# A change to a kernel

A Trainium2 kernel in Tile. Each change is traced through the code before it is run; then its result is given, and at the end why.

## The inputs

From the reference program:

~~~python
D_MODEL = 1024
BATCH = 1
SEQ = 512
DEPTH = 2
N_HEADS = 16
HEAD_DIM = D_MODEL // N_HEADS
N_MIXERS = 2
GRID_W = 64
NA_ROWS = 8
NA_COLS = 16
DIL_GROUPS = ((128, 1), (512, 4), (2048, 16))
N_GROUPS = len(DIL_GROUPS)
BAND_BLOCK = 128
D_FF = -(-8 * D_MODEL // (3 * 256)) * 256
RMS_EPS = 1e-6
NEG_INF = -1e30
N_A_LAYERS = (DEPTH + 1) // 2
N_B_LAYERS = DEPTH // 2
kernel_name = "hybrid_natten_dilated_encoder"
_drawn_inputs = setup_inputs
def setup_inputs(seed: int = 0) -> dict:
    key = jax.random.key(seed)
    ks = jax.random.split(key, 14)
    d = D_MODEL
    def w(k, shape, fan_in):
        return jax.random.normal(k, shape, jnp.float32) * fan_in ** -0.5
    def gain(k):
        return 1.0 + 0.02 * jax.random.normal(k, (DEPTH, d), jnp.float32)
    return {
        "x": jax.random.normal(ks[0], (BATCH, SEQ, d), jnp.float32),
        "norm_mix_pre": gain(ks[1]),
        "norm_mix_post": gain(ks[2]),
        "norm_ffn_pre": gain(ks[3]),
        "norm_ffn_post": gain(ks[4]),
        "na_w_qkv": w(ks[5], (N_A_LAYERS, d, 3 * d), d),
        "na_w_o": w(ks[6], (N_A_LAYERS, d, d), d),
        "na_rpb": 0.5 * jax.random.normal(ks[7], (N_A_LAYERS, N_HEADS, 2 * NA_ROWS - 1, 2 * NA_COLS - 1), jnp.float32),
        "dil_w_qkv": w(ks[8], (N_B_LAYERS, d, N_GROUPS * 3 * d), d),
        "dil_w_o": w(ks[9], (N_B_LAYERS, d, d), d),
        "ffn_w_gate": w(ks[10], (DEPTH, d, D_FF), d),
        "ffn_w_up": w(ks[11], (DEPTH, d, D_FF), d),
        "ffn_w_down": w(ks[12], (DEPTH, D_FF, d), D_FF),
    }
def setup_inputs(seed=0):
    import zlib
    import numpy as np
    out = dict(_drawn_inputs(seed))
    spreads = {}
    factors = {'norm_ffn_post': 3.418}
    for name, (base, spread) in spreads.items():
        noise = np.random.default_rng([zlib.crc32(name.encode()), seed]).standard_normal(out[name].shape)
        drawn = base * np.exp(spread * noise) if base else spread * noise
        out[name] = __import__('jax').numpy.asarray(drawn.astype(out[name].dtype))
    for name, factor in factors.items():
        out[name] = (out[name] * factor).astype(out[name].dtype)
    return out
~~~

## The kernel

This version passes the check below.

~~~python
from contextlib import ExitStack
import numpy as np
import concourse.bass as bass
import concourse.tile as tile
from concourse import mybir
from concourse._compat import with_exitstack
from concourse.masks import make_identity
F32 = mybir.dt.float32
F32R = mybir.dt.float32r
AF = mybir.ActivationFunctionType
ALU = mybir.AluOpType
P = 128
SEQ = 512
D = 1024
KD = D // P
NT = SEQ // P
HEADS = 16
HD = 64
PAIRS = HEADS // 2
FT = 22
COLS = 64
ROWS = 8
EPS = 1e-6
NEG = -1e30
BIG = 3.0e38
SLOPES = [float(np.float32(2.0) ** np.float32(-8.0 * (h + 1) / HEADS)) for h in range(HEADS)]
@with_exitstack
def encoder_kernel(ctx: ExitStack, tc: tile.TileContext, a: dict, out: bass.AP):
    nc = tc.nc
    act, dve, pool, pe = nc.scalar, nc.vector, nc.gpsimd, nc.tensor
    cpool = ctx.enter_context(tc.tile_pool(name="cpool", bufs=1))
    wpool = ctx.enter_context(tc.tile_pool(name="wpool", bufs=5))
    spool = ctx.enter_context(tc.tile_pool(name="spool", bufs=1))
    psum = ctx.enter_context(tc.tile_pool(name="psum", bufs=8, space=bass.MemoryType.PSUM))
    dpool = ctx.enter_context(tc.tile_pool(name="dpool", bufs=1, space=bass.MemoryType.DRAM))
    ident = cpool.tile([P, P], F32, name="ident")
    make_identity(nc, ident)
    mhalf = cpool.tile([P, 1], F32, name="mhalf")
    dve.memset(mhalf, -0.5)
    xh = cpool.tile([P, KD, 64 + SEQ], F32R, name="xh")
    xl = cpool.tile([P, KD, 64 + SEQ], F32R, name="xl")
    spill = [dpool.tile([NT, P, D], F32, name=f"spill{i}") for i in range(3)]
    def bank(name):
        return psum.tile([P, 512], F32, tag="b", name=name)
    def big(ep, name):
        return ep.tile([P, D], F32, tag="big", name=name, bufs=4)
    def small(name, n=1):
        return spool.tile([P, n], F32, tag=f"small{n}", name=name, bufs=16)
    def unit(src, name):
        raw = wpool.tile([P, D], F32, tag="raw", name=f"r_{name}", bufs=3)
        nc.sync.dma_start(raw, src)
        h = wpool.tile([P, D], F32R, tag="wh", name=f"h_{name}")
        l = wpool.tile([P, D], F32R, tag="wl", name=f"l_{name}")
        act.activation(h, raw, AF.Copy)
        dve.tensor_sub(l, raw, h.bitcast(F32))
        return h, l
    def mm3(o, s, m, start, stop):
        pe.matmul(o, s[0], m[1], start=start, stop=False, skip_group_check=True)
        pe.matmul(o, s[1], m[0], start=False, stop=False, skip_group_check=True)
        pe.matmul(o, s[0], m[0], start=False, stop=stop, skip_group_check=True)
    def both(hl, *ix):
        return hl[0][ix], hl[1][ix]
    X = (xh, xl)
    ALL = slice(None)
    def proj_T(o, u, t0, t1, first=64):
        for k in range(KD):
            mm3(o[:, t0:t1], both(u, ALL, slice(k * P, (k + 1) * P)),
                both(X, ALL, k, slice(first + t0, first + t1)), k == 0, k == KD - 1)
    def gain(ep, row, name):
        g = ep.tile([P, D], F32, tag="gain", name=name, bufs=2)
        nc.gpsimd.dma_start(g, bass.AP(tensor=row.tensor, offset=row.offset, ap=[[0, P], [1, D]]))
        return g
    def rstd_of(m0, m1, name):
        v = small(f"v_{name}")
        if m1 is None:
            dve.tensor_scalar(v, m0, EPS, None, op0=ALU.add)
        else:
            dve.tensor_scalar(v, m0, m1, EPS, op0=ALU.add, op1=ALU.add)
        r = small(f"rs_{name}")
        pool.tensor_tensor(r, v, mhalf, op=ALU.pow)
        return r
    def prenorm(ep, x, g, t, name, wrap=False):
        h = big(ep, f"hn_{name}")
        m = small(f"m_{name}")
        act.activation(h, x, AF.Square, scale=1.0 / 32.0, accum_out=m)
        r = rstd_of(m, None, name)
        dve.scalar_tensor_tensor(h, x, r, g, op0=ALU.mult, op1=ALU.mult)
        for hf in range(2):
            p = bank(f"tr_{name}_{hf}")
            for k in range(4):
                pe.transpose(p[:, k * P:(k + 1) * P], h[:, (4 * hf + k) * P:(4 * hf + k + 1) * P], ident)
            p3 = p.rearrange("p (k t) -> p k t", k=4)
            dst = (ALL, slice(4 * hf, 4 * hf + 4), slice(64 + t * P, 64 + (t + 1) * P))
            act.activation(xh[dst], p3, AF.Copy)
            dve.tensor_sub(xl[dst], p3, xh[dst].bitcast(F32))
            if wrap:
                ks = slice(4 * hf, 4 * hf + 4)
                act.activation(xh[:, ks, 0:64], xh[:, ks, SEQ:].bitcast(F32), AF.Copy)
                pool.tensor_copy(xl[:, ks, 0:64], xl[:, ks, SEQ:].bitcast(F32))
    def postnorm(ep, y, g, x, name):
        sq = big(ep, f"ysq_{name}")
        m0, m1 = small(f"ym0_{name}"), small(f"ym1_{name}")
        act.activation(sq[:, :512], y[0], AF.Square, scale=1.0 / 32.0, accum_out=m0)
        act.activation(sq[:, 512:], y[1], AF.Square, scale=1.0 / 32.0, accum_out=m1)
        r = rstd_of(m0, m1, "y" + name)
        for hf in range(2):
            s = slice(hf * 512, hf * 512 + 512)
            dve.scalar_tensor_tensor(sq[:, s], y[hf], r, g[:, s], op0=ALU.mult, op1=ALU.mult)
        dve.tensor_add(x, x, sq)
    def v_quarter(units, name, apool):
        u = [unit(units[kk], f"{name}{kk}") for kk in range(2)]
        vt = apool.tile([P, NT, 256], F32, tag="v", name=f"v_{name}", bufs=4)
        for t2 in range(2):
            p = bank(f"vp_{name}_{t2}")
            for tt in range(2):
                t = 2 * t2 + tt
                for k in range(KD):
                    mm3(p[:, tt * 256:(tt + 1) * 256], both(X, ALL, k, slice(64 + t * P, 64 + (t + 1) * P)),
                        both(u[k // 4], ALL, slice((k % 4) * 256, (k % 4 + 1) * 256)),
                        k == 0, k == KD - 1)
            act.activation(vt[:, 2 * t2:2 * t2 + 2, :], p.rearrange("p (t c) -> p t c", t=2), AF.Copy)
        return vt
    def proj_unit(src, name, first=64):
        u = unit(src, name)
        p = bank(f"pp_{name}")
        proj_T(p, u, 0, SEQ, first)
        return p
    def split_q(apool, p, name):
        q = apool.tile([P, 2, SEQ], F32R, tag="qk", name=f"qs_{name}", bufs=6)
        act.activation(q[0:64, 0], p[0:64], AF.Copy, scale=0.125)
        act.activation(q[64:128, 1], p[64:128], AF.Copy, scale=0.125)
        dve.scalar_tensor_tensor(q[64:128, 0], p[0:64], 0.125, q[0:64, 0].bitcast(F32),
                                 op0=ALU.mult, op1=ALU.subtract)
        dve.scalar_tensor_tensor(q[0:64, 1], p[64:128], 0.125, q[64:128, 1].bitcast(F32),
                                 op0=ALU.mult, op1=ALU.subtract)
        return q
    def split_k(apool, p, name):
        k = apool.tile([P, 2, SEQ], F32R, tag="qk", name=f"kd_{name}", bufs=6)
        kl = apool.tile([P, SEQ], F32R, tag="kl", name=f"kl_{name}", bufs=2)
        act.activation(k[0:64, 0], p[0:64], AF.Copy)
        act.activation(k[64:128, 1], p[64:128], AF.Copy)
        dve.tensor_copy(k[64:128, 0], p[0:64])
        dve.tensor_copy(k[0:64, 1], p[64:128])
        dve.tensor_sub(kl[0:64], p[0:64], k[0:64, 0].bitcast(F32))
        dve.tensor_sub(kl[64:128], p[64:128], k[64:128, 1].bitcast(F32))
        return k, kl
    def score3(o, q, kd, kl, hd, qs, ks):
        r = slice(64 * hd, 64 * hd + 64)
        pe.matmul(o, q[(ALL, hd) + qs], kd[(ALL, hd) + ks], start=True, stop=False)
        pe.matmul(o, q[(r, hd) + qs], kl[(r,) + ks], start=False, stop=True)
    def out_proj(ep, w, ots, layer, src):
        y = [bank(f"yo{layer}_{t}") for t in range(NT)]
        g1 = gain(ep, a["g_mix_post"][layer], f"gmq{layer}")
        g2 = gain(ep, a["g_ffn_pre"][layer], f"gfn{layer}")
        for kk in range(4):
            u = unit(w[0, kk], f"wo0{kk}_{layer}")
            for k2 in range(2):
                k = 2 * kk + k2
                for t in range(NT):
                    mm3(y[t], ots(k, t), both(u, ALL, slice(k2 * 512, k2 * 512 + 512)), k == 0, k == KD - 1)
        us = [unit(w[1, kk], f"wo1{kk}_{layer}") for kk in range(4)]
        for t in range(NT):
            y1 = bank(f"yo1_{t}_{layer}")
            for k in range(KD):
                mm3(y1, ots(k, t), both(us[k // 2], ALL, slice((k % 2) * 512, (k % 2) * 512 + 512)),
                    k == 0, k == KD - 1)
            x = big(ep, f"xo{layer}_{t}")
            nc.gpsimd.dma_start(x, src[t])
            postnorm(ep, (y[t], y1), g1, x, f"o{layer}_{t}")
            nc.gpsimd.dma_start(spill[2 * layer][t], x)
            prenorm(ep, x, g2, t, f"o{layer}_{t}")
    def ffn(ep, layer, apool):
        wg, wu, wd = a["wg"], a["wu"], a["wd"]
        hid = []
        def finish(f, pg, pu):
            s = ep.tile([P, 512], F32, tag="silu", name=f"s_{layer}_{f}", bufs=2)
            act.activation(s, pg, AF.Silu)
            dve.tensor_mul(s, s, pu)
            hh = apool.tile([P, 2, SEQ], F32R, tag="hid", name=f"hid_{layer}_{f}", bufs=FT)
            act.activation(hh[:, 0], s, AF.Copy)
            dve.tensor_sub(hh[:, 1], s, hh[:, 0].bitcast(F32))
            hid.append(hh)
        u, b = {}, {}
        for f in range(2):
            u[f, 0] = unit(wg[layer, f], f"g{layer}_{f}")
            u[f, 1] = unit(wu[layer, f], f"u{layer}_{f}")
            b[f, 0], b[f, 1] = bank(f"pg{layer}_{f}"), bank(f"pu{layer}_{f}")
        for hf in range(2):
            for f in range(2):
                for i in range(2):
                    proj_T(b[f, i], u[f, i], hf * 256, hf * 256 + 256)
        for f in range(2):
            finish(f, b[f, 0], b[f, 1])
        for f in range(2, FT):
            pg = proj_unit(wg[layer, f], f"g{layer}_{f}")
            pu = proj_unit(wu[layer, f], f"u{layer}_{f}")
            finish(f, pg, pu)
        y = [[bank(f"yd{layer}_{t}_{hf}") for hf in range(2)] for t in range(NT)]
        gp = gain(ep, a["g_ffn_post"][layer], f"gfp{layer}")
        if layer == 0:
            gn = gain(ep, a["g_mix_pre"][1], "gmp1")
        tail = 4
        def dmm(t, f, ud):
            for hf in range(2):
                mm3(y[t][hf], (hid[f][:, 0, t * P:(t + 1) * P], hid[f][:, 1, t * P:(t + 1) * P]),
                    both(ud, ALL, slice(hf * 512, hf * 512 + 512)), f == 0, f == FT - 1)
        for f in range(FT - tail):
            ud = unit(wd[layer, f], f"d{layer}_{f}")
            for t in range(NT):
                dmm(t, f, ud)
        uds = [unit(wd[layer, f], f"d{layer}_{f}") for f in range(FT - tail, FT)]
        for t in range(NT):
            for f in range(FT - tail, FT):
                dmm(t, f, uds[f - FT + tail])
            x = big(ep, f"xd{layer}_{t}")
            nc.gpsimd.dma_start(x, spill[2 * layer][t])
            postnorm(ep, y[t], gp, x, f"d{layer}_{t}")
            if layer == 1:
                nc.sync.dma_start(out[t], x)
            else:
                nc.gpsimd.dma_start(spill[1][t], x)
                prenorm(ep, x, gn, t, f"n{layer}_{t}")
    with tc.tile_pool(name="ep0", bufs=1) as ep:
        g0 = gain(ep, a["g_mix_pre"][0], "gmp0")
        for t in range(NT):
            x0 = big(ep, f"x0_{t}")
            nc.sync.dma_start(x0, a["x_cols"][t])
            prenorm(ep, x0, g0, t, f"a{t}", wrap=t == NT - 1)
    ropool = tc.tile_pool(name="rp0", bufs=1, side="right")
    rp = ropool.__enter__()
    rv = rp.tile([P, KD, 2, SEQ], F32R, name="ot0")
    with ExitStack() as l0:
        ap0 = l0.enter_context(tc.tile_pool(name="ap0", bufs=1))
        vq = [v_quarter(a["na_v"][qd], f"n{qd}", ap0) for qd in range(4)]
        pts = []
        for i in range(3):
            pt = ap0.tile([P, 1024], F32, name=f"pt0_{i}")
            dve.memset(pt[:, 448:576], 0.0)
            pts.append(pt)
        n_pt = 0
        for j in range(PAIRS):
            q = split_q(ap0, proj_unit(a["na_qk"][j], f"nq{j}", 0), f"n{j}")
            kd, kl = split_k(ap0, proj_unit(a["na_qk"][8 + j], f"nk{j}"), f"n{j}")
            o = bank(f"o0_{j}")
            for hd in range(2):
                h = 2 * j + hd
                bt = ap0.tile([P, 384], F32, tag="bias", name=f"b0_{h}", bufs=3)
                nc.gpsimd.dma_start(bt, a["na_bias"][h])
                pt = pts[n_pt % 3]
                n_pt += 1
                pr = [ap0.tile([P, 512], F32, tag="p", name=f"p0_{h}_{i}", bufs=4) for i in range(2)]
                mn = small(f"mn0_{h}", 4)
                sm = small(f"sm0_{h}", 4)
                rc = small(f"rc0_{h}", 4)
                sb = [bank(f"s0_{h}_{i}") for i in range(2)]
                kw = kd[:, hd].rearrange("p (b t) -> p b t", b=4)[:, 0:4:3, :]
                kwl = kl[64 * hd:64 * hd + 64].rearrange("p (b t) -> p b t", b=4)[:, 0:4:3, :]
                pe.matmul(sb[0][:, 0:256], q[:, hd, 0:P], kw, start=True, stop=False)
                pe.matmul(sb[0][:, 0:256], q[64 * hd:64 * hd + 64, hd, 0:P], kwl, start=False, stop=True)
                for i in range(3):
                    dst = sb[(i + 1) // 2][:, ((i + 1) % 2) * 256:((i + 1) % 2) * 256 + 256]
                    score3(dst, q, kd, kl, hd, (slice(P + P * i, 2 * P + P * i),), (slice(P * i, P * i + 256),))
                for e in range(2):
                    r = slice(64 * e, 64 * e + 64)
                    dve.tensor_tensor_reduce(pr[0][r, 0:128], sb[0][r, 128 - 128 * e:256 - 128 * e], bt[r, 256:384],
                                             -1.0, BIG, ALU.add, ALU.min, mn[r, 0:1])
                views = [pr[0][:, 0:128], pr[0][:, 128:384], pr[1][:, 0:256], pr[1][:, 256:512]]
                for i in range(3):
                    src = sb[(i + 1) // 2][:, ((i + 1) % 2) * 256:((i + 1) % 2) * 256 + 256]
                    dve.tensor_tensor_reduce(views[i + 1], src, bt[:, 0:256], -1.0, BIG, ALU.add, ALU.min,
                                             mn[:, i + 1:i + 2])
                for i in range(4):
                    act.activation(views[i], views[i], AF.Exp, bias=mn[:, i:i + 1], scale=-1.0,
                                   accum_out=sm[:, i:i + 1])
                dve.reciprocal(rc, sm)
                for i in range(4):
                    pool.tensor_scalar(views[i], views[i], rc[:, i:i + 1], 1.0, op0=ALU.mult, op1=ALU.mult)
                ta, tb = bank(f"ta0_{h}"), bank(f"tb0_{h}")
                eT = views[0]
                pe.transpose(ta[:, 0:128], views[1][:, 128:256], ident)
                pe.transpose(ta[:, 128:256], views[2][:, 0:128], ident)
                pe.transpose(ta[:, 320:448], views[1][:, 0:128], ident)
                pe.transpose(ta[:, 256:320], eT[64:128, :], ident[64:128, 64:128])
                pe.transpose(tb[:, 0:128], views[3][:, 128:256], ident)
                pe.transpose(tb[:, 128:192], eT[0:64, :], ident[0:64, 0:64])
                pe.transpose(tb[:, 192:320], views[2][:, 128:256], ident)
                pe.transpose(tb[:, 320:448], views[3][:, 0:128], ident)
                act.activation(pt[:, 0:448], ta[:, 0:448], AF.Copy)
                dve.tensor_copy(pt[:, 576:1024], tb[:, 0:448])
                ro = slice(64 * hd, 64 * hd + 64)
                vv = vq[j // 2]
                c = (h % 4) * 64
                for n, (kt, q0, p0) in enumerate(((0, 0, 256), (3, 256, 512), (1, 64, 0), (2, 192, 768))):
                    pe.matmul(o[ro, q0:q0 + 256], vv[:, kt, c:c + 64], pt[:, p0:p0 + 256],
                              start=n == 0, stop=n == 3, skip_group_check=True)
            o4 = o.rearrange("p (m r i) -> p m r i", r=4, i=ROWS)
            rh, rl = (rv[:, j, i].rearrange("p (r m i) -> p m r i", r=4, i=ROWS) for i in range(2))
            act.activation(rh, o4, AF.Copy)
            dve.tensor_sub(rl, o4, rh.bitcast(F32))
    epool = tc.tile_pool(name="ep1", bufs=1)
    ep = epool.__enter__()
    def ots(k, t):
        return tuple(rv[:, k, i, t * P:(t + 1) * P] for i in range(2))
    out_proj(ep, a["na_o"], ots, 0, a["x_cls"])
    ropool.__exit__(None, None, None)
    with tc.tile_pool(name="fp0", bufs=1, side="right") as fp:
        ffn(ep, 0, fp)
    epool.__exit__(None, None, None)
    ropool = tc.tile_pool(name="rp1", bufs=1, side="right")
    rp = ropool.__enter__()
    rv1 = rp.tile([P, KD, 2, SEQ], F32R, name="ot1")
    with ExitStack() as l1:
        ap1 = l1.enter_context(tc.tile_pool(name="ap1", bufs=1))
        dist = ap1.tile([P, 1152], F32, name="dist")
        nc.gpsimd.dma_start(dist, a["dist"])
        for qd in range(4):
            vg = [v_quarter(a["dil_v"][g, qd], f"d{g}_{qd}", ap1) for g in range(3)]
            for j in (2 * qd, 2 * qd + 1):
                q0 = split_q(ap1, proj_unit(a["dil_qk"][0, 0, j], f"dq0_{j}"), f"d{j}")
                kd, kl = split_k(ap1, proj_unit(a["dil_qk"][0, 1, j], f"dk0_{j}"), f"d{j}")
                qf, kf = [], []
                for g in (1, 2):
                    t_ = ap1.tile([P, 2, SEQ], F32, tag="qk", name=f"qk{g}_{j}", bufs=6)
                    act.activation(t_[:, 0], proj_unit(a["dil_qk"][g, 0, j], f"dq{g}_{j}"), AF.Copy, scale=0.125)
                    dve.tensor_copy(t_[:, 1], proj_unit(a["dil_qk"][g, 1, j], f"dk{g}_{j}"))
                    qf.append(t_[:, 0])
                    kf.append(t_[:, 1])
                o = bank(f"o1_{j}")
                bts = []
                for hd in range(2):
                    bt = ap1.tile([P, 1152], F32, tag="bias1", name=f"b1_{2 * j + hd}", bufs=2)
                    pool.tensor_scalar(bt, dist, SLOPES[2 * j + hd], 1.0, op0=ALU.mult, op1=ALU.mult)
                    bts.append(bt)
                for hf in range(2):
                    for hd in range(2):
                        h = 2 * j + hd
                        bt = bts[hd]
                        rw = slice(64 * hd, 64 * hd + 64)
                        pt = ap1.tile([P, 6, 2, P], F32, tag="pt", name=f"pt1_{h}_{hf}", bufs=3)
                        for c2 in range(2):
                            c = 2 * hf + c2
                            cs = slice(c * P, (c + 1) * P)
                            nm = f"{h}_{c}"
                            s1, s2 = bank(f"s1_{nm}"), bank(f"s2_{nm}")
                            score3(s1, q0, kd, kl, hd, (cs,), (ALL,))
                            for g in range(2):
                                pe.matmul(s2[:, g * P:(g + 1) * P], qf[g][rw, cs], kf[g][rw, cs],
                                          start=True, stop=True)
                            x = ap1.tile([P, 768], F32, tag="p", name=f"p1_{nm}", bufs=3)
                            ma, mb, sm, rc = (small(f"{n}_{nm}") for n in ("ma", "mb", "sm", "rc"))
                            dve.tensor_tensor_reduce(x[:, :512], s1, bt[:, (3 - c) * P:(7 - c) * P], -1.0, BIG,
                                                     ALU.add, ALU.min, ma)
                            dve.tensor_tensor_reduce(x[:, 512:], s2[:, :256], bt[:, 896:], -1.0, ma,
                                                     ALU.add, ALU.min, mb)
                            act.activation(x, x, AF.Exp, bias=mb, scale=-1.0, accum_out=sm)
                            dve.reciprocal(rc, sm)
                            pool.tensor_scalar(x, x, rc, 1.0, op0=ALU.mult, op1=ALU.mult)
                            ta, tb = bank(f"ta1_{nm}"), bank(f"tb1_{nm}")
                            for k in range(4):
                                pe.transpose(ta[:, k * P:(k + 1) * P], x[:, k * P:(k + 1) * P], ident)
                            for k in range(2):
                                pe.transpose(tb[:, k * P:(k + 1) * P], x[:, (4 + k) * P:(5 + k) * P], ident)
                            act.activation(pt[:, 0:4, c2, :], ta.rearrange("p (k t) -> p k t", k=4), AF.Copy)
                            dve.tensor_copy(pt[:, 4:6, c2, :], tb[:, :256].rearrange("p (k t) -> p k t", k=2))
                        c0 = (h % 4) * 64
                        for k in range(4):
                            pe.matmul(o[rw, hf * 256:hf * 256 + 256], vg[0][:, k, c0:c0 + 64], pt[:, k],
                                      start=hf == 0 and k == 0, stop=False, skip_group_check=True)
                        for c2 in range(2):
                            c = 2 * hf + c2
                            for g in (1, 2):
                                pe.matmul(o[rw, c * P:(c + 1) * P], vg[g][:, c, c0:c0 + 64], pt[:, 3 + g, c2],
                                          start=False, stop=hf == 1 and c2 == 1 and g == 2, skip_group_check=True)
                act.activation(rv1[:, j, 0], o, AF.Copy)
                dve.tensor_sub(rv1[:, j, 1], o, rv1[:, j, 0].bitcast(F32))
    epool = tc.tile_pool(name="ep2", bufs=1)
    ep = epool.__enter__()
    def ots1(k, t):
        return tuple(rv1[:, k, i, t * P:(t + 1) * P] for i in range(2))
    out_proj(ep, a["dil_o"], ots1, 1, spill[1])
    ropool.__exit__(None, None, None)
    with tc.tile_pool(name="fp1", bufs=1, side="right") as fp:
        ffn(ep, 1, fp)
    epool.__exit__(None, None, None)
def _blocks(w, cols):
    n = w.shape[1] // cols
    return w.reshape(KD, P, n, cols).transpose(2, 1, 0, 3).reshape(n, P, KD * cols)
def _v_units(w):
    return w.reshape(2, 4, P, 4, 256).transpose(3, 0, 2, 1, 4).reshape(4, 2, P, D)
def _o_units(w):
    return w.reshape(4, 2, P, 2, 512).transpose(3, 0, 2, 1, 4).reshape(2, 4, P, D)
def _na_bias(rpb):
    pad = np.concatenate([rpb, np.full((HEADS, 15, 1), NEG, rpb.dtype)], axis=2)
    cq, i = np.divmod(np.arange(P), ROWS)
    cc, r = np.divmod(np.arange(256), ROWS)
    ri = r[None] - i[:, None] + 7
    rel = cc[None] - cq[:, None]
    inner = pad[:, ri, np.where((rel >= 0) & (rel < 16), rel + 7, 31)]
    cc, r = np.divmod(np.arange(P), ROWS)
    ri = r[None] - i[:, None] + 7
    edge = pad[:, ri, cc[None] - (cq % 8)[:, None] + np.where(cq < 8, 7, 15)[:, None]]
    return np.concatenate([inner, edge], axis=2)
def _dist():
    m, i = np.divmod(np.arange(P), ROWS)
    d = 64 * (i[:, None] - i[None]) + 4 * (m[:, None] - m[None])
    blocks = []
    for e in range(7):
        s = np.abs(d + 3 - e)
        blocks.append(np.where(s <= 64, -s, NEG))
    s = np.abs(d)
    blocks.append(np.where(s <= 256, -s, NEG))
    blocks.append(np.where(s % 16 == 0, -s, NEG))
    return np.concatenate(blocks, axis=1).astype(np.float32)
def kernel(x, norm_mix_pre, norm_mix_post, norm_ffn_pre, norm_ffn_post, na_w_qkv, na_w_o, na_rpb,
           dil_w_qkv, dil_w_o, ffn_w_gate, ffn_w_up, ffn_w_down):
    import concourse.bacc as bacc
    from concourse.bass_utils import run_bass_kernel_spmd
    x = np.asarray(x)[0]
    na_w, dil_w = np.asarray(na_w_qkv)[0], np.asarray(dil_w_qkv)[0]
    dq = dil_w.reshape(D, 3, 3, D)
    arrays = {
        "x_cols": x.reshape(ROWS, COLS, D).transpose(1, 0, 2).reshape(NT, P, D),
        "x_cls": x.reshape(ROWS, 16, 4, D).transpose(2, 1, 0, 3).reshape(NT, P, D),
        "g_mix_pre": norm_mix_pre,
        "g_mix_post": norm_mix_post,
        "g_ffn_pre": norm_ffn_pre,
        "g_ffn_post": norm_ffn_post,
        "na_qk": _blocks(na_w[:, :2 * D], P),
        "na_v": _v_units(na_w[:, 2 * D:]),
        "na_o": _o_units(np.asarray(na_w_o)[0]),
        "na_bias": _na_bias(np.asarray(na_rpb)[0]),
        "dil_qk": np.stack([np.stack([_blocks(dq[:, g, i], P) for i in range(2)]) for g in range(3)]),
        "dil_v": np.stack([_v_units(dq[:, g, 2]) for g in range(3)]),
        "dil_o": _o_units(np.asarray(dil_w_o)[0]),
        "dist": _dist(),
        "wg": np.stack([_blocks(w, P) for w in np.asarray(ffn_w_gate)]),
        "wu": np.stack([_blocks(w, P) for w in np.asarray(ffn_w_up)]),
        "wd": np.asarray(ffn_w_down).reshape(2, FT, P, D),
    }
    arrays = {n: np.ascontiguousarray(v) for n, v in arrays.items()}
    nc = bacc.Bacc("TRN2", target_bir_lowering=False, num_devices=1)
    aps = {n: nc.dram_tensor(n, v.shape, mybir.dt.from_np(v.dtype), kind="ExternalInput").ap()
           for n, v in arrays.items()}
    out = nc.dram_tensor("out", (NT, P, D), F32, kind="ExternalOutput").ap()
    with tile.TileContext(nc) as tc:
        encoder_kernel(tc, aps, out)
    r = run_bass_kernel_spmd(nc, [arrays], core_ids=[0])
    y = r.results[0]["out"]
    return np.ascontiguousarray(y.reshape(4, 16, ROWS, D).transpose(2, 1, 0, 3).reshape(1, SEQ, D))
~~~

## The check

Each version is built for the chip and then run in the instruction-level simulator with its race detector on. The run must end, and the outputs must be finite and agree with the reference within bounds. A version can fail by a data race, a semaphore race, a deadlock, NaN or inf, wrong values, a read of memory that it has not written, or a refusal by the build. The simulator fills memory that was never written with NaN and refuses most reads of bytes that still belong to an earlier tile. Tile gives a tile its slot at its first write; tiles of one tag take their slots in the order in which the code first writes them, while other ready work may be reordered; a deadlock over slots is found when the kernel is built.

## Change 1, to the kernel above

~~~diff
--- before.py
+++ after.py
@@ -23,6 +23,7 @@
 EPS = 1e-6
 NEG = -1e30
 BIG = 3.0e38
+BANKS = {"pp": 2, "s": 3, "t": 2, "o": 1}
 SLOPES = [float(np.float32(2.0) ** np.float32(-8.0 * (h + 1) / HEADS)) for h in range(HEADS)]
 @with_exitstack
 def encoder_kernel(ctx: ExitStack, tc: tile.TileContext, a: dict, out: bass.AP):
@@ -30,8 +31,8 @@
     act, dve, pool, pe = nc.scalar, nc.vector, nc.gpsimd, nc.tensor
     cpool = ctx.enter_context(tc.tile_pool(name="cpool", bufs=1))
     wpool = ctx.enter_context(tc.tile_pool(name="wpool", bufs=5))
+    psum = ctx.enter_context(tc.tile_pool(name="psum", bufs=1, space=bass.MemoryType.PSUM))
     spool = ctx.enter_context(tc.tile_pool(name="spool", bufs=1))
-    psum = ctx.enter_context(tc.tile_pool(name="psum", bufs=8, space=bass.MemoryType.PSUM))
     dpool = ctx.enter_context(tc.tile_pool(name="dpool", bufs=1, space=bass.MemoryType.DRAM))
     ident = cpool.tile([P, P], F32, name="ident")
     make_identity(nc, ident)
@@ -40,17 +41,17 @@
     xh = cpool.tile([P, KD, 64 + SEQ], F32R, name="xh")
     xl = cpool.tile([P, KD, 64 + SEQ], F32R, name="xl")
     spill = [dpool.tile([NT, P, D], F32, name=f"spill{i}") for i in range(3)]
-    def bank(name):
-        return psum.tile([P, 512], F32, tag="b", name=name)
+    def bank(use, name):
+        return psum.tile([P, 512], F32, tag=use, name=name, bufs=BANKS[use])
     def big(ep, name):
         return ep.tile([P, D], F32, tag="big", name=name, bufs=4)
     def small(name, n=1):
         return spool.tile([P, n], F32, tag=f"small{n}", name=name, bufs=16)
-    def unit(src, name):
+    def unit(src, name, hl=wpool):
         raw = wpool.tile([P, D], F32, tag="raw", name=f"r_{name}", bufs=3)
         nc.sync.dma_start(raw, src)
-        h = wpool.tile([P, D], F32R, tag="wh", name=f"h_{name}")
-        l = wpool.tile([P, D], F32R, tag="wl", name=f"l_{name}")
+        h = hl.tile([P, D], F32R, tag="wh", name=f"h_{name}")
+        l = hl.tile([P, D], F32R, tag="wl", name=f"l_{name}")
         act.activation(h, raw, AF.Copy)
         dve.tensor_sub(l, raw, h.bitcast(F32))
         return h, l
@@ -86,7 +87,7 @@
         r = rstd_of(m, None, name)
         dve.scalar_tensor_tensor(h, x, r, g, op0=ALU.mult, op1=ALU.mult)
         for hf in range(2):
-            p = bank(f"tr_{name}_{hf}")
+            p = bank("t", f"tr_{name}_{hf}")
             for k in range(4):
                 pe.transpose(p[:, k * P:(k + 1) * P], h[:, (4 * hf + k) * P:(4 * hf + k + 1) * P], ident)
             p3 = p.rearrange("p (k t) -> p k t", k=4)
@@ -111,7 +112,7 @@
         u = [unit(units[kk], f"{name}{kk}") for kk in range(2)]
         vt = apool.tile([P, NT, 256], F32, tag="v", name=f"v_{name}", bufs=4)
         for t2 in range(2):
-            p = bank(f"vp_{name}_{t2}")
+            p = bank("pp", f"vp_{name}_{t2}")
             for tt in range(2):
                 t = 2 * t2 + tt
                 for k in range(KD):
@@ -120,9 +121,9 @@
                         k == 0, k == KD - 1)
             act.activation(vt[:, 2 * t2:2 * t2 + 2, :], p.rearrange("p (t c) -> p t c", t=2), AF.Copy)
         return vt
-    def proj_unit(src, name, first=64):
+    def proj_unit(src, name, first=64, use="pp"):
         u = unit(src, name)
-        p = bank(f"pp_{name}")
+        p = bank(use, f"pp_{name}")
         proj_T(p, u, 0, SEQ, first)
         return p
     def split_q(apool, p, name):
@@ -149,26 +150,20 @@
         pe.matmul(o, q[(ALL, hd) + qs], kd[(ALL, hd) + ks], start=True, stop=False)
         pe.matmul(o, q[(r, hd) + qs], kl[(r,) + ks], start=False, stop=True)
     def out_proj(ep, w, ots, layer, src):
-        y = [bank(f"yo{layer}_{t}") for t in range(NT)]
         g1 = gain(ep, a["g_mix_post"][layer], f"gmq{layer}")
         g2 = gain(ep, a["g_ffn_pre"][layer], f"gfn{layer}")
-        for kk in range(4):
-            u = unit(w[0, kk], f"wo0{kk}_{layer}")
-            for k2 in range(2):
-                k = 2 * kk + k2
-                for t in range(NT):
-                    mm3(y[t], ots(k, t), both(u, ALL, slice(k2 * 512, k2 * 512 + 512)), k == 0, k == KD - 1)
-        us = [unit(w[1, kk], f"wo1{kk}_{layer}") for kk in range(4)]
-        for t in range(NT):
-            y1 = bank(f"yo1_{t}_{layer}")
-            for k in range(KD):
-                mm3(y1, ots(k, t), both(us[k // 2], ALL, slice((k % 2) * 512, (k % 2) * 512 + 512)),
-                    k == 0, k == KD - 1)
-            x = big(ep, f"xo{layer}_{t}")
-            nc.gpsimd.dma_start(x, src[t])
-            postnorm(ep, (y[t], y1), g1, x, f"o{layer}_{t}")
-            nc.gpsimd.dma_start(spill[2 * layer][t], x)
-            prenorm(ep, x, g2, t, f"o{layer}_{t}")
+        with tc.tile_pool(name=f"op{layer}", bufs=3) as op:
+            us = [unit(w[k], f"wo{k}_{layer}", op if k > 4 else wpool) for k in range(KD)]
+            for t in range(NT):
+                y = [bank(("pp", "s")[t % 2], f"yo{layer}_{t}_{hf}") for hf in range(2)]
+                for k in range(KD):
+                    for hf in range(2):
+                        mm3(y[hf], ots(k, t), both(us[k], ALL, slice(hf * 512, hf * 512 + 512)), k == 0, k == KD - 1)
+                x = big(ep, f"xo{layer}_{t}")
+                nc.gpsimd.dma_start(x, src[t])
+                postnorm(ep, y, g1, x, f"o{layer}_{t}")
+                nc.gpsimd.dma_start(spill[2 * layer][t], x)
+                prenorm(ep, x, g2, t, f"o{layer}_{t}")
     def ffn(ep, layer, apool):
         wg, wu, wd = a["wg"], a["wu"], a["wd"]
         hid = []
@@ -184,7 +179,7 @@
         for f in range(2):
             u[f, 0] = unit(wg[layer, f], f"g{layer}_{f}")
             u[f, 1] = unit(wu[layer, f], f"u{layer}_{f}")
-            b[f, 0], b[f, 1] = bank(f"pg{layer}_{f}"), bank(f"pu{layer}_{f}")
+            b[f, 0], b[f, 1] = bank("pp", f"pg{layer}_{f}"), bank("s", f"pu{layer}_{f}")
         for hf in range(2):
             for f in range(2):
                 for i in range(2):
@@ -193,9 +188,10 @@
             finish(f, b[f, 0], b[f, 1])
         for f in range(2, FT):
             pg = proj_unit(wg[layer, f], f"g{layer}_{f}")
-            pu = proj_unit(wu[layer, f], f"u{layer}_{f}")
+            pu = proj_unit(wu[layer, f], f"u{layer}_{f}", use="s")
             finish(f, pg, pu)
-        y = [[bank(f"yd{layer}_{t}_{hf}") for hf in range(2)] for t in range(NT)]
+        use = ("pp", "pp", "s", "s", "s", "o", "t", "t")
+        y = [[bank(use[2 * t + hf], f"yd{layer}_{t}_{hf}") for hf in range(2)] for t in range(NT)]
         gp = gain(ep, a["g_ffn_post"][layer], f"gfp{layer}")
         if layer == 0:
             gn = gain(ep, a["g_mix_pre"][1], "gmp1")
@@ -241,7 +237,7 @@
         for j in range(PAIRS):
             q = split_q(ap0, proj_unit(a["na_qk"][j], f"nq{j}", 0), f"n{j}")
             kd, kl = split_k(ap0, proj_unit(a["na_qk"][8 + j], f"nk{j}"), f"n{j}")
-            o = bank(f"o0_{j}")
+            o = bank("o", f"o0_{j}")
             for hd in range(2):
                 h = 2 * j + hd
                 bt = ap0.tile([P, 384], F32, tag="bias", name=f"b0_{h}", bufs=3)
@@ -252,7 +248,7 @@
                 mn = small(f"mn0_{h}", 4)
                 sm = small(f"sm0_{h}", 4)
                 rc = small(f"rc0_{h}", 4)
-                sb = [bank(f"s0_{h}_{i}") for i in range(2)]
+                sb = [bank("s", f"s0_{h}_{i}") for i in range(2)]
                 kw = kd[:, hd].rearrange("p (b t) -> p b t", b=4)[:, 0:4:3, :]
                 kwl = kl[64 * hd:64 * hd + 64].rearrange("p (b t) -> p b t", b=4)[:, 0:4:3, :]
                 pe.matmul(sb[0][:, 0:256], q[:, hd, 0:P], kw, start=True, stop=False)
@@ -275,7 +271,7 @@
                 dve.reciprocal(rc, sm)
                 for i in range(4):
                     pool.tensor_scalar(views[i], views[i], rc[:, i:i + 1], 1.0, op0=ALU.mult, op1=ALU.mult)
-                ta, tb = bank(f"ta0_{h}"), bank(f"tb0_{h}")
+                ta, tb = bank("t", f"ta0_{h}"), bank("t", f"tb0_{h}")
                 eT = views[0]
                 pe.transpose(ta[:, 0:128], views[1][:, 128:256], ident)
                 pe.transpose(ta[:, 128:256], views[2][:, 0:128], ident)
@@ -325,7 +321,7 @@
                     dve.tensor_copy(t_[:, 1], proj_unit(a["dil_qk"][g, 1, j], f"dk{g}_{j}"))
                     qf.append(t_[:, 0])
                     kf.append(t_[:, 1])
-                o = bank(f"o1_{j}")
+                o = bank("o", f"o1_{j}")
                 bts = []
                 for hd in range(2):
                     bt = ap1.tile([P, 1152], F32, tag="bias1", name=f"b1_{2 * j + hd}", bufs=2)
@@ -341,7 +337,7 @@
                             c = 2 * hf + c2
                             cs = slice(c * P, (c + 1) * P)
                             nm = f"{h}_{c}"
-                            s1, s2 = bank(f"s1_{nm}"), bank(f"s2_{nm}")
+                            s1, s2 = bank("s", f"s1_{nm}"), bank("s", f"s2_{nm}")
                             score3(s1, q0, kd, kl, hd, (cs,), (ALL,))
                             for g in range(2):
                                 pe.matmul(s2[:, g * P:(g + 1) * P], qf[g][rw, cs], kf[g][rw, cs],
@@ -355,7 +351,7 @@
                             act.activation(x, x, AF.Exp, bias=mb, scale=-1.0, accum_out=sm)
                             dve.reciprocal(rc, sm)
                             pool.tensor_scalar(x, x, rc, 1.0, op0=ALU.mult, op1=ALU.mult)
-                            ta, tb = bank(f"ta1_{nm}"), bank(f"tb1_{nm}")
+                            ta, tb = bank("t", f"ta1_{nm}"), bank("t", f"tb1_{nm}")
                             for k in range(4):
                                 pe.transpose(ta[:, k * P:(k + 1) * P], x[:, k * P:(k + 1) * P], ident)
                             for k in range(2):
@@ -387,8 +383,6 @@
     return w.reshape(KD, P, n, cols).transpose(2, 1, 0, 3).reshape(n, P, KD * cols)
 def _v_units(w):
     return w.reshape(2, 4, P, 4, 256).transpose(3, 0, 2, 1, 4).reshape(4, 2, P, D)
-def _o_units(w):
-    return w.reshape(4, 2, P, 2, 512).transpose(3, 0, 2, 1, 4).reshape(2, 4, P, D)
 def _na_bias(rpb):
     pad = np.concatenate([rpb, np.full((HEADS, 15, 1), NEG, rpb.dtype)], axis=2)
     cq, i = np.divmod(np.arange(P), ROWS)
@@ -427,11 +421,11 @@
         "g_ffn_post": norm_ffn_post,
         "na_qk": _blocks(na_w[:, :2 * D], P),
         "na_v": _v_units(na_w[:, 2 * D:]),
-        "na_o": _o_units(np.asarray(na_w_o)[0]),
+        "na_o": np.asarray(na_w_o)[0].reshape(KD, P, D),
         "na_bias": _na_bias(np.asarray(na_rpb)[0]),
         "dil_qk": np.stack([np.stack([_blocks(dq[:, g, i], P) for i in range(2)]) for g in range(3)]),
         "dil_v": np.stack([_v_units(dq[:, g, 2]) for g in range(3)]),
-        "dil_o": _o_units(np.asarray(dil_w_o)[0]),
+        "dil_o": np.asarray(dil_w_o)[0].reshape(KD, P, D),
         "dist": _dist(),
         "wg": np.stack([_blocks(w, P) for w in np.asarray(ffn_w_gate)]),
         "wu": np.stack([_blocks(w, P) for w in np.asarray(ffn_w_up)]),
@@ -442,7 +436,7 @@
     aps = {n: nc.dram_tensor(n, v.shape, mybir.dt.from_np(v.dtype), kind="ExternalInput").ap()
            for n, v in arrays.items()}
     out = nc.dram_tensor("out", (NT, P, D), F32, kind="ExternalOutput").ap()
-    with tile.TileContext(nc) as tc:
+    with tile.TileContext(nc, schedule_with_timeline_sim=True) as tc:
         encoder_kernel(tc, aps, out)
     r = run_bass_kernel_spmd(nc, [arrays], core_ids=[0])
     y = r.results[0]["out"]
~~~

### Trace

**Step 1. The hunks in order.**
- `BANKS = {"pp": 2, "s": 3, "t": 2, "o": 1}`: a constant.
- `psum` is opened before `spool` with `bufs=1`; `bank(use, name)` replaces one tag `b` of 8 slots by four tags with their own counts.
- `unit(..., hl=wpool)`: the `wh`/`wl` tiles may come from another pool; `raw` stays in `wpool`.
- `prenorm` banks take tag `t`; `v_quarter` takes `pp`; `proj_unit` takes `pp` or a `use` argument.
- `out_proj`: eight whole weight rows, three of them in a new pool `op`, and y banks alternating between `pp` and `s`.
- `ffn`: gate in `pp`, up in `s`; the eight y banks take `("pp","pp","s","s","s","o","t","t")`.
- Attention: `o` in `o`, scores in `s`, transposes in `t`.
- Host: `na_o` and `dil_o` become `reshape(KD, P, D)`; `_o_units` is gone.
- `TileContext(nc, schedule_with_timeline_sim=True)`.

**Step 2. Bank count.** 2 + 3 + 2 + 1 = 8, each tile [P, 512] fp32 = 2 KiB, one bank. The Trainium skill's PSUM page gives 8 banks per partition, so the space fits exactly. The pools entered on `ctx` close last-in first-out, and moving `psum` above `spool` keeps that order.

**Step 3. Do the output-projection weights still match?** Formerly unit `w[hf, kk]` held, at column k2\*512 + c, the element of row (2kk+k2)\*128 + p and column hf\*512 + c. Now `w[k]` is [P, D] with row k\*128 + p, and the matmul reads `slice(hf * 512, hf * 512 + 512)`. For k = 5, hf = 1 both give row 640 + p, column 512 + c. The values agree.

**Step 4. Slots and space in `out_proj`.** k = 0..4 fill the five `wh` slots of `wpool`; k = 5, 6, 7 fill the three of `op`. All eight live through the t loop, and nothing else asks for `wh` inside it. `raw` cycles through 3 slots, each freed after the two split instructions. `op` adds 3 × 8192 = 24576 bytes while `rp` (32768) is open, and closes before `fp` (22 × 4096 = 90112) opens. The earlier use beside `fp` is unchanged, so space closes.

**Step 5. Banks in `out_proj`.** t = 0 takes two `pp`, t = 1 two `s`, t = 2 two `pp`, t = 3 two `s`. `prenorm` takes `t`, which no y holds here. Each y bank has one accumulation group, started at k = 0 in its own bank, so interleaving hf does not clear another group's bits. At t = 2, y waits only for postnorm 0, whose `big` tiles do not depend on it. This part is sound.

**Step 6. Attention.** Per head in layer 0: two `s`, two `t`, with `o` held over two heads. Releases: `s` after the reduces, `t` after the copies to `pt`, `o` after `rh`/`rl`. None needs a later tile of its own tag. In layer 1, `s1`, `s2`, `ta`, `tb` behave likewise, and projections use `pp` alone. For the next pair, `o1_{j+1}` waits for the copies of `o1_j`, which depend only on earlier work.

**Step 7. `ffn`, first half.** Four units for f = 0, 1 fit in five slots; banks are two `pp` and two `s`. For f = 2 onward, one `pp` and one `s` per trip are released by `finish`. No cycle.

**Step 8. `ffn`, second half: which banks do y hold?** With index 2t + hf: y[0] = pp, pp; y[1] = s, s; y[2] = s, o; y[3] = t, t. At f = 0 all four t write, so all eight banks are taken at once, and each stays taken until its postnorm has read it. Is a bank wanted meanwhile? In layer 0 the tail loop runs

`postnorm(ep, y[t], gp, x, ...)` then `prenorm(ep, x, gn, t, f"n{layer}_{t}")`,

and prenorm takes `p = bank("t", f"tr_{name}_{hf}")` for its transposes. Both `t` slots belong to y[3][0] and y[3][1]. So the transposes of t = 0 cannot start until postnorm of t = 3 has read a y[3] bank to the end. The freed `pp` banks of y[0] are of no use to tag `t`.

**Step 9. Can the scheduler go round it?** Other ready work may move ahead, so dmm for t = 1, 2, 3 may overtake the blocked transposes. The question is whether postnorm of t = 3 can run with every transpose pending. It needs tiles of `big`, which has `bufs=4`. The first writes come in this order: xd0, ysq0, hn0, xd1, ysq1, hn1, xd2, ysq2, hn2, xd3, ysq3.

- t = 0: xd0, ysq0, hn0 take three slots. ysq0 is freed after `dve.tensor_add(x, x, sq)`; xd0 after the spill store and the two prenorm reads. hn0 is read by `pe.transpose(p[...], h[...], ident)`, which has no bank, so hn0 stays.
- t = 1: with hn0 held, three slots serve xd1, ysq1, hn1. Afterwards hn0 and hn1 stay.
- t = 2: two slots serve xd2 and ysq2. ysq2 is freed by the add and hn2 takes its slot; xd2 is then freed. hn0, hn1, hn2 stay.
- t = 3: xd3 takes the fourth slot. ysq3 is the first output of `act.activation(sq[:, :512], y[0], AF.Square, ...)` and finds no slot.

**Step 10. Closing the circle.** ysq3 waits for a `big` slot. xd3 cannot be released, since `tensor_add` needs ysq3. hn0, hn1 and hn2 can be released only by their transposes. The transposes need a `t` bank. Each `t` bank is released only after its Square and `scalar_tensor_tensor`, both of which write ysq3. The cycle is ysq3 → hn0 → tr bank → y[3] → ysq3.

Does a different order avoid it? The order of first writes within `big` is that of the code, so ysq3 cannot precede hn0..hn2. If PE work were kept in code order, the block would come sooner, at the t = 0 transposes in front of dmm(1). No schedule escapes.

**Step 11. Is it met in layer 1?** There `layer == 1` stores straight to `out` with no prenorm, so the same assignment would be harmless. Layer 0 comes first and is enough.

**Step 12. The remaining places.** `schedule_with_timeline_sim=True` selects a scheduling mode whose implementation is not printed; the Trainium skill does not say more, and the cycle does not depend on the schedule. No new operand crosses an engine rule: the y banks are still written by PE and read by ACT and DVE, with one PSUM tensor input per DVE instruction.

**Step 13. Weighing.** The host layout, the `op` pool and the attention tags hold up. The one fault is giving y[3] both `t` banks while three earlier prenorms of layer 0 need them, with only four `big` slots to park their inputs. It is certain on every order and is a slot cycle, so the forecast is that the build finds a deadlock before anything runs.

Verdict before the run: it deadlocks (chance of passing: 4 in 100).

### Result

The version deadlocked.

~~~text
DeadlockException: Deadlock detected!
Tile tr_n0_0_0_4655 (needed by I-4656, InstMatmult from kernel.py::92) is waiting for a slot of tag 't' of pool 'psum' (bufs=2); all of that tag's slots are held by yd0_3_0_4038, yd0_3_1_4039.
Tile h_d2_01_5097 (needed by I-5099, InstActivation from kernel.py::55) is waiting for a slot of tag 'wh' of pool 'wpool' (bufs=5); all of that tag's slots are held by h_d0_00_4865, h_d0_01_4871, h_d1_00_4978, h_d1_01_4984, h_d2_00_5091.
Tile r_dq1_0_5278 (needed by I-5279, InstDMACopy from kernel.py::52) is waiting for a slot of tag 'raw' of pool 'wpool' (bufs=3); all of that tag's slots are held by r_d2_01_5095, r_dk0_0_5238, r_dq0_0_5202.
Tile ysq_d0_3_4817 (needed by I-4820, InstActivation from kernel.py::104) is waiting for a slot of tag 'big' of pool 'ep1' (bufs=4); all of that tag's slots are held by hn_n0_0_4647, hn_n0_1_4708, hn_n0_2_4769, xd0_3_4815.
If the tiles on a line above must be live at the same time, raise bufs= for their tag or give some of them another tag.
  line 439, in kernel: with tile.TileContext(nc, schedule_with_timeline_sim=True) as tc:
~~~

## Trying a fix

Steps 8 to 10 found it: `tr_n0_0_0` needs a `t` slot, both held by `yd0_3_0` and `yd0_3_1`, while `ysq_d0_3` waits on `big`, held by `hn_n0_0` to `hn_n0_2` and `xd0_3`. The repair gives the `t` banks to y[0], whose postnorm precedes every transpose.

~~~diff
--- before.py
+++ after.py
@@ -191,5 +191,5 @@
             pu = proj_unit(wu[layer, f], f"u{layer}_{f}", use="s")
             finish(f, pg, pu)
-        use = ("pp", "pp", "s", "s", "s", "o", "t", "t")
+        use = ("t", "t", "pp", "pp", "s", "s", "s", "o")
         y = [[bank(use[2 * t + hf], f"yd{layer}_{t}_{hf}") for hf in range(2)] for t in range(NT)]
         gp = gain(ep, a["g_ffn_post"][layer], f"gfp{layer}")
~~~

The tuple still names two `t`, two `pp`, three `s` and one `o`, so all eight banks fit. Postnorm 0 frees both `t` banks before prenorm 0 asks for one, and each `hn` is then released in turn. The `wh` and `raw` lines of layer 1 wait on the blocked `xh` and `xl`, so they should clear. The remaining risk is a fault in layer 1 or in the timeline schedule that this deadlock hid; it is small. Chance of passing: 90 in 100.

The patched version passed the check.

The run confirms that the build finds a slot for every tile and that the outputs agree; the patched version was not run on a chip. The patch cures the cycle and keeps all four tags and their counts. The `pp`, `s` and `o` banks each belong to a y bank two places later in the tuple, so these come free one postnorm later. The `op` pool and the timeline schedule passed only together with the rest, so neither is proven alone.

## Why change 1 failed

The rule is that a first write waits until a slot of its own tag is free, as the check's description and the message show. A tile may therefore not hold the last slot of a tag that earlier work still asks for, where its own read-out cannot finish before that work has run. Here the read-out of y[3] needs a `big` slot, and only the waiting transposes can free one. Before the change one tag `b` with eight slots protected these lines: any y bank that a postnorm had read could serve the next transposes.

On a chip. The build stops while the instructions are being ordered, so no program exists and nothing reaches a chip.

The trace in hindsight. Steps 8 to 10 decided it, and they hold. The result settles the doubt of step 9, whether the scheduler could run t = 3 ahead: it got as far as xd3 and stopped at ysq3. Step 12 left `schedule_with_timeline_sim=True` unseen; the patched version keeps that flag and passes, so the flag alone is not the cause. Step 11, that layer 1 would be harmless under the old assignment, was not run.

To carry over. When one PSUM tag is split into several, list for each tag which long-lived tiles hold it and which tile next asks for it before they are read out. A freed bank of another tag does not help, and the `bufs` of the tiles in between bounds how far later work can run ahead.
